# Reordered head transposes, weight splits and top-k rounds around the latent-attention loop

A Trainium2 kernel in raw Bass, reviewed for correctness before it was run.

## The reference

~~~python
import jax, jax.numpy as jnp
from jax import lax
import numpy as np
import math
D_MODEL = 1024
BATCH = 1
SEQ = 512
DEPTH = 1
CHUNK = 64
EPS = 1e-6
N_BRANCH = 2
CONV_DIM = D_MODEL
CONV_WIDTH = 3
SSM_EXPAND = 2
D_SSM = SSM_EXPAND * D_MODEL
SSM_HEAD_DIM = 64
SSM_HEADS = D_SSM // SSM_HEAD_DIM
SSM_GROUPS = 8
SSM_STATE = 128
SSM_CONV_WIDTH = 4
SSM_CONV_DIM = D_SSM + 2 * SSM_GROUPS * SSM_STATE
DT_MIN = 1e-3
DT_MAX = 1e-1
D_FF = 4 * D_MODEL
N_MOD = 6
def proj_sizes():
    return (N_BRANCH * D_MODEL,
            CONV_DIM, CONV_DIM, CONV_DIM,
            D_SSM,
            SSM_CONV_DIM,
            SSM_HEADS)
def rms_norm(x, w):
    xf = x.astype(jnp.float32)
    y = xf * lax.rsqrt(jnp.mean(xf * xf, axis=-1, keepdims=True) + EPS)
    return (y * w.astype(jnp.float32)).astype(x.dtype)
def causal_depthwise_conv(x, w):
    k = w.shape[0]
    return lax.conv_general_dilated(
        x, w[:, None, :].astype(x.dtype), window_strides=(1,), padding=((k - 1, 0),),
        dimension_numbers=('NWC', 'WIO', 'NWC'), feature_group_count=x.shape[-1])
def ssd_scan(x, a, b, c):
    bsz, seqlen, h, p = x.shape
    g, n = b.shape[-2:]
    r = h // g
    nc = seqlen // CHUNK
    def to_chunks(t):
        return jnp.moveaxis(t.reshape(bsz, nc, CHUNK, *t.shape[2:]), 1, 0)
    xs = (to_chunks(x.reshape(bsz, seqlen, g, r, p)),
          to_chunks(a.reshape(bsz, seqlen, g, r)),
          to_chunks(b), to_chunks(c))
    tril = jnp.tril(jnp.ones((CHUNK, CHUNK), dtype=bool))[None, :, :, None, None]
    def step(state, inp):
        xq, aq, bq, cq = inp
        a_cum = jnp.cumsum(aq, axis=1)
        seg = a_cum[:, :, None] - a_cum[:, None, :]
        decay = jnp.exp(jnp.where(tril, seg, -jnp.inf))
        scores = jnp.einsum('btgn,bsgn->btsg', cq, bq)
        y_diag = jnp.einsum('btsg,btsgr,bsgrp->btgrp', scores, decay, xq)
        y_off = jnp.einsum('btgn,bgrpn->btgrp', cq, state) * jnp.exp(a_cum)[..., None]
        to_end = jnp.exp(a_cum[:, -1:] - a_cum)
        new_state = (state * jnp.exp(a_cum[:, -1])[..., None, None]
                     + jnp.einsum('bsgn,bsgr,bsgrp->bgrpn', bq, to_end, xq))
        return new_state, y_diag + y_off
    state0 = jnp.zeros((bsz, g, r, p, n), jnp.float32)
    _, y = lax.scan(step, state0, xs)
    return jnp.moveaxis(y, 0, 1).reshape(bsz, seqlen, h, p)
def mixer_sublayer(u, w_in, conv_w, ssm_conv_w, ssm_conv_b, dt_bias, a_log, d_skip,
                   ssm_norm_w, w_conv_out, w_ssm_out, w_o):
    bsz, seqlen, _ = u.shape
    proj = u @ w_in
    split_at = [int(v) for v in np.cumsum(proj_sizes())[:-1]]
    gl, cb, cc, cx, z, xbc, dt = jnp.split(proj, split_at, axis=-1)
    y_conv = cb * causal_depthwise_conv(cc * cx, conv_w)
    p_conv = y_conv @ w_conv_out
    xbc = jax.nn.silu(causal_depthwise_conv(xbc, ssm_conv_w) + ssm_conv_b.astype(xbc.dtype))
    xbc = xbc.astype(jnp.float32)
    xs, bs, cs = jnp.split(xbc, [D_SSM, D_SSM + SSM_GROUPS * SSM_STATE], axis=-1)
    xs = xs.reshape(bsz, seqlen, SSM_HEADS, SSM_HEAD_DIM)
    bs = bs.reshape(bsz, seqlen, SSM_GROUPS, SSM_STATE)
    cs = cs.reshape(bsz, seqlen, SSM_GROUPS, SSM_STATE)
    dt = jax.nn.softplus(dt.astype(jnp.float32) + dt_bias.astype(jnp.float32))
    a = -jnp.exp(a_log.astype(jnp.float32))
    y = ssd_scan(xs * dt[..., None], dt * a, bs, cs)
    y = y + d_skip.astype(jnp.float32)[:, None] * xs
    y = y.reshape(bsz, seqlen, D_SSM) * jax.nn.silu(z.astype(jnp.float32))
    yg = y.reshape(bsz, seqlen, SSM_GROUPS, D_SSM // SSM_GROUPS)
    yg = yg * lax.rsqrt(jnp.mean(yg * yg, axis=-1, keepdims=True) + EPS)
    y = (yg.reshape(bsz, seqlen, D_SSM) * ssm_norm_w.astype(jnp.float32)).astype(u.dtype)
    p_ssm = y @ w_ssm_out
    g_conv, g_ssm = jnp.split(jax.nn.sigmoid(gl), 2, axis=-1)
    merged = g_conv * p_conv + g_ssm * p_ssm
    return merged @ w_o
def first_inputs(seed: int = 0) -> dict:
    key = jax.random.key(seed)
    ks = jax.random.split(key, 24)
    d_proj = sum(proj_sizes())
    f32 = jnp.float32
    def nrm(k, shape, scale):
        return jax.random.normal(k, shape, f32) * scale
    dt0 = jnp.exp(jax.random.uniform(ks[10], (DEPTH, SSM_HEADS), f32,
                                     np.log(DT_MIN), np.log(DT_MAX)))
    dt_bias = dt0 + jnp.log(-jnp.expm1(-dt0))
    return {
        "x": nrm(ks[0], (BATCH, SEQ, D_MODEL), 1.0),
        "c": nrm(ks[1], (BATCH, D_MODEL), 1.0),
        "w_ada": nrm(ks[2], (DEPTH, D_MODEL, N_MOD * D_MODEL), 0.5 * D_MODEL ** -0.5),
        "b_ada": nrm(ks[3], (DEPTH, N_MOD * D_MODEL), 0.02),
        "ln1": 1.0 + nrm(ks[4], (DEPTH, D_MODEL), 0.1),
        "ln2": 1.0 + nrm(ks[5], (DEPTH, D_MODEL), 0.1),
        "w_in": nrm(ks[6], (DEPTH, D_MODEL, d_proj), D_MODEL ** -0.5),
        "conv_w": nrm(ks[7], (DEPTH, CONV_WIDTH, CONV_DIM), CONV_WIDTH ** -0.5),
        "ssm_conv_w": nrm(ks[8], (DEPTH, SSM_CONV_WIDTH, SSM_CONV_DIM), SSM_CONV_WIDTH ** -0.5),
        "ssm_conv_b": nrm(ks[9], (DEPTH, SSM_CONV_DIM), 0.01),
        "dt_bias": dt_bias,
        "a_log": jnp.log(jax.random.uniform(ks[11], (DEPTH, SSM_HEADS), f32, 1.0, 16.0)),
        "d_skip": 1.0 + nrm(ks[12], (DEPTH, SSM_HEADS), 0.1),
        "ssm_norm_w": 1.0 + nrm(ks[13], (DEPTH, D_SSM), 0.1),
        "w_conv_out": nrm(ks[14], (DEPTH, CONV_DIM, D_MODEL), CONV_DIM ** -0.5),
        "w_ssm_out": nrm(ks[15], (DEPTH, D_SSM, D_MODEL), D_SSM ** -0.5),
        "w_o": nrm(ks[16], (DEPTH, D_MODEL, D_MODEL), D_MODEL ** -0.5),
        "w_up": nrm(ks[17], (DEPTH, D_MODEL, D_FF), D_MODEL ** -0.5),
        "w_down": nrm(ks[18], (DEPTH, D_FF, D_MODEL), D_FF ** -0.5),
        "final_norm": 1.0 + nrm(ks[19], (D_MODEL,), 0.1),
    }
def first_block(x, c, w_ada, b_ada, ln1, ln2, w_in, conv_w, ssm_conv_w, ssm_conv_b,
              dt_bias, a_log, d_skip, ssm_norm_w, w_conv_out, w_ssm_out, w_o,
              w_up, w_down, final_norm):
    bsz = x.shape[0]
    c_act = jax.nn.silu(c)
    for i in range(DEPTH):
        mod = (c_act @ w_ada[i] + b_ada[i]).reshape(bsz, N_MOD, D_MODEL)[:, :, None, :]
        shift1, scale1, gate1 = mod[:, 0], mod[:, 1], mod[:, 2]
        shift2, scale2, gate2 = mod[:, 3], mod[:, 4], mod[:, 5]
        u = rms_norm(x, ln1[i]) * (1.0 + scale1) + shift1
        mix = mixer_sublayer(u, w_in[i], conv_w[i], ssm_conv_w[i], ssm_conv_b[i], dt_bias[i],
                             a_log[i], d_skip[i], ssm_norm_w[i], w_conv_out[i],
                             w_ssm_out[i], w_o[i])
        x = x + gate1 * mix
        u2 = rms_norm(x, ln2[i]) * (1.0 + scale2) + shift2
        hid = jnp.square(jax.nn.relu(u2 @ w_up[i]))
        x = x + gate2 * (hid @ w_down[i])
    return rms_norm(x, final_norm)
N_HEADS_A = 8
HEAD_DIM_A = 64
N_IDX_HEADS = 16
IDX_DIM = 64
TOPK_MAX = 256
N_HEADS_B = 8
QK_NOPE_DIM = 64
QK_ROPE_DIM = 32
V_DIM_B = 64
Q_LORA = 384
KV_LORA = 256
D_MIX = N_HEADS_A * HEAD_DIM_A + N_HEADS_B * V_DIM_B
D_FF_2 = 2816
ROPE_THETA = 10000.0
Q_BLOCK = 128
PROJ_SIZES = (
    N_HEADS_A * HEAD_DIM_A,
    HEAD_DIM_A,
    HEAD_DIM_A,
    N_IDX_HEADS * IDX_DIM,
    IDX_DIM,
    N_IDX_HEADS,
    Q_LORA,
    KV_LORA,
    QK_ROPE_DIM,
)
D_PROJ = sum(PROJ_SIZES)
def rmsnorm(x, g):
    xf = x.astype(jnp.float32)
    y = xf * lax.rsqrt(jnp.mean(xf * xf, axis=-1, keepdims=True) + EPS)
    return (y * g.astype(jnp.float32)).astype(x.dtype)
def swiglu(x, w_gate, w_up, w_down):
    return (jax.nn.silu(x @ w_gate) * (x @ w_up)) @ w_down
def rope_tables(seq_len, dim):
    pos = jnp.arange(seq_len, dtype=jnp.float32)
    inv_freq = ROPE_THETA ** (-jnp.arange(0, dim, 2, dtype=jnp.float32) / dim)
    ang = pos[:, None] * inv_freq[None, :]
    return jnp.cos(ang), jnp.sin(ang)
def apply_rope(x, cos, sin):
    shape = (cos.shape[0],) + (1,) * (x.ndim - 3) + (cos.shape[1],)
    c = cos.reshape(shape)
    s = sin.reshape(shape)
    xf = x.astype(jnp.float32)
    x1, x2 = jnp.split(xf, 2, axis=-1)
    return jnp.concatenate([x1 * c - x2 * s, x1 * s + x2 * c], axis=-1).astype(x.dtype)
def block_slice(a, start):
    return lax.dynamic_slice_in_dim(a, start, Q_BLOCK, axis=1)
def dsa_sparse_attention(q, k, v, q_idx, k_idx, w_idx):
    B, T = q.shape[0], q.shape[1]
    top_k = min(TOPK_MAX, T // 4)
    n_blocks = T // Q_BLOCK
    key_pos = jnp.arange(T)
    scale = HEAD_DIM_A ** -0.5
    idx_scale = (N_IDX_HEADS * IDX_DIM) ** -0.5
    def one_block(i):
        s0 = i * Q_BLOCK
        qb = block_slice(q, s0)
        qib = block_slice(q_idx, s0)
        wb = block_slice(w_idx, s0).astype(jnp.float32) * idx_scale
        qpos = s0 + jnp.arange(Q_BLOCK)
        causal = key_pos[None, :] <= qpos[:, None]
        idx_logits = jnp.einsum('bqhd,bsd->bqhs', qib, k_idx).astype(jnp.float32)
        score = jnp.einsum('bqh,bqhs->bqs', wb, jax.nn.relu(idx_logits))
        score = jnp.where(causal[None], score, -jnp.inf)
        _, sel = lax.top_k(score, top_k)
        valid = sel <= qpos[None, :, None]
        kg = jax.vmap(lambda kb, ib: kb[ib])(k, sel)
        vg = jax.vmap(lambda vb, ib: vb[ib])(v, sel)
        att = jnp.einsum('bqhd,bqkd->bqhk', qb, kg).astype(jnp.float32) * scale
        att = jnp.where(valid[:, :, None, :], att, -jnp.inf)
        p = jax.nn.softmax(att, axis=-1)
        return jnp.einsum('bqhk,bqkd->bqhd', p.astype(vg.dtype), vg)
    out = lax.map(one_block, jnp.arange(n_blocks))
    return jnp.moveaxis(out, 0, 1).reshape(B, T, N_HEADS_A * HEAD_DIM_A)
def mla_attention(c_q, c_kv, k_rope, g_q_lat, g_kv_lat, w_uq, w_ukv, cos_b, sin_b):
    B, T = c_q.shape[0], c_q.shape[1]
    n_blocks = T // Q_BLOCK
    key_pos = jnp.arange(T)
    scale = (QK_NOPE_DIM + QK_ROPE_DIM) ** -0.5
    q = (rmsnorm(c_q, g_q_lat) @ w_uq).reshape(B, T, N_HEADS_B, QK_NOPE_DIM + QK_ROPE_DIM)
    q_nope, q_pe = q[..., :QK_NOPE_DIM], q[..., QK_NOPE_DIM:]
    q_pe = apply_rope(q_pe, cos_b, sin_b)
    kv = (rmsnorm(c_kv, g_kv_lat) @ w_ukv).reshape(B, T, N_HEADS_B, QK_NOPE_DIM + V_DIM_B)
    k_nope, v = kv[..., :QK_NOPE_DIM], kv[..., QK_NOPE_DIM:]
    k_pe = apply_rope(k_rope, cos_b, sin_b)
    def one_block(i):
        s0 = i * Q_BLOCK
        qn = block_slice(q_nope, s0)
        qp = block_slice(q_pe, s0)
        qpos = s0 + jnp.arange(Q_BLOCK)
        causal = key_pos[None, :] <= qpos[:, None]
        s = (jnp.einsum('bqhd,bshd->bhqs', qn, k_nope)
             + jnp.einsum('bqhr,bsr->bhqs', qp, k_pe)).astype(jnp.float32) * scale
        s = jnp.where(causal[None, None], s, -jnp.inf)
        p = jax.nn.softmax(s, axis=-1)
        return jnp.einsum('bhqs,bshd->bqhd', p.astype(v.dtype), v)
    out = lax.map(one_block, jnp.arange(n_blocks))
    return jnp.moveaxis(out, 0, 1).reshape(B, T, N_HEADS_B * V_DIM_B)
def second_inputs(seed: int = 0) -> dict:
    key = jax.random.key(seed)
    ks = jax.random.split(key, 20)
    def w(k, shape, fan_in):
        return jax.random.normal(k, shape, jnp.float32) * (fan_in ** -0.5)
    def gain(k, shape):
        return 1.0 + 0.1 * jax.random.normal(k, shape, jnp.float32)
    L = DEPTH
    return {
        "x": jax.random.normal(ks[0], (BATCH, SEQ, D_MODEL), jnp.float32),
        "g_ffn1": gain(ks[1], (L, D_MODEL)),
        "w1_gate": w(ks[2], (L, D_MODEL, D_FF_2), D_MODEL),
        "w1_up": w(ks[3], (L, D_MODEL, D_FF_2), D_MODEL),
        "w1_down": w(ks[4], (L, D_FF_2, D_MODEL), D_FF_2),
        "g_mix": gain(ks[5], (L, D_MODEL)),
        "w_in": w(ks[6], (L, D_MODEL, D_PROJ), D_MODEL),
        "g_q_lat": gain(ks[7], (L, Q_LORA)),
        "g_kv_lat": gain(ks[8], (L, KV_LORA)),
        "w_uq": w(ks[9], (L, Q_LORA, N_HEADS_B * (QK_NOPE_DIM + QK_ROPE_DIM)), Q_LORA),
        "w_ukv": w(ks[10], (L, KV_LORA, N_HEADS_B * (QK_NOPE_DIM + V_DIM_B)), KV_LORA),
        "w_out": w(ks[11], (L, D_MIX, D_MODEL), D_MIX),
        "g_ffn2": gain(ks[12], (L, D_MODEL)),
        "w2_gate": w(ks[13], (L, D_MODEL, D_FF_2), D_MODEL),
        "w2_up": w(ks[14], (L, D_MODEL, D_FF_2), D_MODEL),
        "w2_down": w(ks[15], (L, D_FF_2, D_MODEL), D_FF_2),
        "g_final": gain(ks[16], (D_MODEL,)),
    }
def second_block(x, g_ffn1, w1_gate, w1_up, w1_down, g_mix, w_in, g_q_lat, g_kv_lat,
              w_uq, w_ukv, w_out, g_ffn2, w2_gate, w2_up, w2_down, g_final):
    B, T, _ = x.shape
    cos_a, sin_a = rope_tables(T, HEAD_DIM_A)
    cos_i, sin_i = rope_tables(T, IDX_DIM)
    cos_b, sin_b = rope_tables(T, QK_ROPE_DIM)
    split_points = [int(v) for v in np.cumsum(PROJ_SIZES)[:-1]]
    for l in range(DEPTH):
        x = x + 0.5 * swiglu(rmsnorm(x, g_ffn1[l]), w1_gate[l], w1_up[l], w1_down[l])
        h = rmsnorm(x, g_mix[l])
        p = h @ w_in[l]
        qa, ka, va, qi, ki, wi, cq, ckv, kr = jnp.split(p, split_points, axis=-1)
        qa = apply_rope(qa.reshape(B, T, N_HEADS_A, HEAD_DIM_A), cos_a, sin_a)
        ka = apply_rope(ka, cos_a, sin_a)
        qi = apply_rope(qi.reshape(B, T, N_IDX_HEADS, IDX_DIM), cos_i, sin_i)
        ki = apply_rope(ki, cos_i, sin_i)
        out_a = dsa_sparse_attention(qa, ka, va, qi, ki, wi)
        out_b = mla_attention(cq, ckv, kr, g_q_lat[l], g_kv_lat[l], w_uq[l], w_ukv[l], cos_b, sin_b)
        x = x + jnp.concatenate([out_a, out_b], axis=-1) @ w_out[l]
        x = x + 0.5 * swiglu(rmsnorm(x, g_ffn2[l]), w2_gate[l], w2_up[l], w2_down[l])
    return rmsnorm(x, g_final)
def setup_inputs(seed=0):
    out = dict(first_inputs(seed))
    for name, value in second_inputs(seed + 1).items():
        if name != "x":
            out[name + "_2"] = value
    return out
def reference(
    x, c, w_ada, b_ada, ln1, ln2, w_in, conv_w, ssm_conv_w, ssm_conv_b, dt_bias, a_log, d_skip,
    ssm_norm_w, w_conv_out, w_ssm_out, w_o, w_up, w_down, final_norm, g_ffn1_2, w1_gate_2,
    w1_up_2, w1_down_2, g_mix_2, w_in_2, g_q_lat_2, g_kv_lat_2, w_uq_2, w_ukv_2, w_out_2,
    g_ffn2_2, w2_gate_2, w2_up_2, w2_down_2, g_final_2,
):
    x = first_block(
        x, c, w_ada, b_ada, ln1, ln2, w_in, conv_w, ssm_conv_w, ssm_conv_b, dt_bias, a_log,
        d_skip, ssm_norm_w, w_conv_out, w_ssm_out, w_o, w_up, w_down, final_norm,
    )
    return second_block(
        x, g_ffn1_2, w1_gate_2, w1_up_2, w1_down_2, g_mix_2, w_in_2, g_q_lat_2, g_kv_lat_2,
        w_uq_2, w_ukv_2, w_out_2, g_ffn2_2, w2_gate_2, w2_up_2, w2_down_2, g_final_2,
    )
_drawn_inputs = setup_inputs
def setup_inputs(seed=0):
    import zlib
    import numpy as np
    out = dict(_drawn_inputs(seed))
    spreads = {}
    factors = {'ssm_conv_b': 8.0,
     'd_skip': 4.972,
     'g_q_lat_2': 5.78,
     'g_kv_lat_2': 3.131,
     'g_ffn2_2': 3.033}
    for name, (base, spread) in spreads.items():
        noise = np.random.default_rng([zlib.crc32(name.encode()), seed]).standard_normal(out[name].shape)
        drawn = base * np.exp(spread * noise) if base else spread * noise
        out[name] = __import__('jax').numpy.asarray(drawn.astype(out[name].dtype))
    for name, factor in factors.items():
        out[name] = (out[name] * factor).astype(out[name].dtype)
    return out
~~~

## The kernel before

This version passed the check below.

Parts that the change does not touch are left out, as marked.

~~~python
from contextlib import ExitStack, contextmanager
import numpy as np
import concourse.bass as bass
from concourse import mybir
F32 = mybir.dt.float32
F32R = mybir.dt.float32r
ALU = mybir.AluOpType
ACT = mybir.ActivationFunctionType
AX_X = mybir.AxisListType.X
P = 128
T = 512
TB = T // P
D = 1024
KB = D // P
UC = 256
UNIT = KB * UC
EPS = 1e-6
NEG = -1e30
TAKEN = -3e38
HEADS, HEAD_DIM = 32, 64
D_SSM = HEADS * HEAD_DIM
GROUPS, STATE = 8, 128
RH = HEADS // GROUPS
GW = RH * HEAD_DIM
CONV_BLOCKS = (D_SSM + 2 * GROUPS * STATE) // P
XB = D_SSM // P
C_GL, C_CB, C_CC, C_CX, C_Z = 0, 2 * D, 3 * D, 4 * D, 5 * D
C_X = C_Z + D_SSM
C_B = C_X + D_SSM
C_C = C_B + GROUPS * STATE
C_DT = C_C + GROUPS * STATE
D_FF = 4 * D
D_FF_2 = 2816
NH, HD = 8, 64
IDX_HEADS = 16
TOPK = 128
ROPE = 32
QH = HD + ROPE
LATB = 5
C_KA, C_QI, C_KI, C_LAT, C_KR = 512, 640, 1664, 1744, 2384
M_VA, M_KI, M_WI, M_KR, M_W = 64, 128, 192, 208, 240
TILES_START = KB
TILES_SCAN = TILES_START + 1 + GROUPS * (6 + 8) + 8
TILES_BEFORE_UP = TILES_SCAN + 8 + 16 + 16 + 8
TILES_BEFORE_MIX2 = TILES_SCAN + 8 + 16 + 16 + 8 + 64 + 68
VECS, VROWS = 24, 77
PAD = 12
HALVES = (slice(0, T // 2), slice(T // 2, T))
OPS_BEFORE_OUT = KB + 2 * GROUPS + 2 * KB
XREADY_END = 8 + 8 + 32 + 8 + 24 + 8 + 24 + 8
NLAT, NALL = 32, 64
STEPS = NALL + 6
B_TURN, B_FIRST, B_EVERY = {32: 4, 33: 5, 34: 6, 37: 7}, 39, 3
OWN = 5
SPLIT_B_HIGH, SPLIT_B_LOW, SPLIT_A_HIGH, SPLIT_A_LOW = 43, 45, 50, 52
Q_PART, Q_ROPE, Q_SPLIT, Q_TURN = (0, 3, 6, 10, 14, 18, 21, 24), (4, 11, 19, 26), 19, 29
A_TURN = {46: 0, 54: 1, 62: 2}
POOL_OF_FOUR = LATB + 2 + 4 * (2 + 12) + 3 * 4
SOFF = {1: 0, 2: 256, 3: 640}
# ... lines 60 to 98 left out
def build(nc, a, out):
    ctx = ExitStack()
    with ctx:
        def sem(name):
            return ctx.enter_context(nc.semaphore(name))
        def fixed(name, shape, dt=F32):
            return ctx.enter_context(nc.sbuf_tensor(name, shape, dt))
# ... lines 106 to 134 left out
        G = [ctx.enter_context(nc.psum_tensor(f"G{b}", [P, T], F32)) for b in range(4)]
        X = [ctx.enter_context(nc.psum_tensor(f"X{b}", [P, T], F32)) for b in range(4)]
        def phase(*specs):
            with ExitStack() as st:
                return [st.enter_context(nc.sbuf_tensor(s[0], s[1], s[2] if len(s) > 2 else F32)) for s in specs]
# ... lines 140 to 155 left out
        DT, AC, EAC, TOEND, EEND, TMP = range(6)
# ... lines 157 to 168 left out
        fraw = [fraw0, fraw1]
        (kF, otok, pT, qF, qaF, kaF, kiF, va, wix, score, tab64, tab32, qtok, rtmp, vt, rl, biasM, rtok, sm1, nmx,
         sums, rec, m8) = after_a(
            "_t", ("kF", [QH, NH, T]), ("otok", [P, TB, D]), ("pT", [P, 2, T]), ("qF", [QH, NH, T]),
            ("qaF", [P, 4, T]), ("kaF", [P, T]), ("kiF", [P, T]), ("va", [P, TB, HD]), ("wix", [P, TB, IDX_HEADS]),
            ("score", [P, 1152]), ("tab64", [P, 2, TB, HD]), ("tab32", [P, 2, TB, ROPE]), ("qtok", [P, TB, 4 * QH]),
            ("rtmp", [P, T]), ("vt", [P, TB, D // 2]), ("rl", [P, 2, T]), ("biasM", [P, T]),
            ("rtok", [P, 2, TB]), ("sm1", [P, 8]), ("nmx", [P, 16]), ("sums", [P, 16]), ("rec", [P, 16]),
# ... lines 177 to 194 left out
        tile_done = sem("tile_done")
        g_free = [sem(f"g_free{b}") for b in range(4)]
        aux_done = sem("aux_done")
        x_free = [sem(f"x_free{b}") for b in range(4)]
        gone = sem("gone")
        dve_step, act_step = sem("dve_step"), sem("act_step")
        vec_ready = sem("vec_ready")
        x_ready = sem("x_ready")
        sq_ready, ss_added, rt_ready = sem("sq_ready"), sem("ss_added"), sem("rt_ready")
        val_ready, val_hi = sem("val_ready"), sem("val_hi")
        act_ready = sem("act_ready")
        ada_acc, ada_used = sem("ada_acc"), sem("ada_used")
        dskip_ready = sem("dskip_ready")
        sg_ready, sg_used = sem("sg_ready"), sem("sg_used")
        c_ready = sem("c_ready")
        gf_ready, fx_ready = sem("gf_ready"), sem("fx_ready")
        gr_ready = sem("gr_ready")
        prep_a, prep_v = sem("prep_a"), sem("prep_v")
        acT_ready = sem("acT_ready")
        pre_ready, cv_ready, xf_ready = sem("pre_ready"), sem("cv_ready"), sem("xf_ready")
        xw_ready = sem("xw_ready")
        seg_ready, exp_ready, m_ready = sem("seg_ready"), sem("exp_ready"), sem("m_ready")
        st_ready, ytok_ready, yf_ready = sem("st_ready"), sem("ytok_ready"), sem("yf_ready")
        act_saved, bc_landed = sem("act_saved"), sem("bc_landed")
        k_ready, fm_ready = sem("k_ready"), sem("fm_ready")
        rl_ready, rl_used = sem("rl_ready"), sem("rl_used")
        lat_ready, lat_sum, lat_done = sem("lat_ready"), sem("lat_sum"), sem("lat_done")
        pool_done = sem("pool_done")
        lg_done, sm_ready, p_ready = sem("lg_done"), sem("sm_ready"), sem("p_ready")
        pT_ready, pv_done, o_ready = sem("pT_ready"), sem("pv_done"), sem("o_ready")
        tab_ready = sem("tab_ready")
        xa_ready, half_done = sem("xa_ready"), sem("half_done")
        xg_ready, r4_ready = sem("xg_ready"), sem("r4_ready")
        first_scaled, second_scaled, out_done = sem("first_scaled"), sem("second_scaled"), sem("out_done")
        acum_dram = nc.dram_tensor("acum_dram", [HEADS, T], F32, kind="Internal").ap()
        def cols(w):
            return w.rearrange("(k p) n -> p k n", p=P)
        w_in, w_conv, w_o = cols(a["w_in"][0]), cols(a["w_conv_out"][0]), cols(a["w_o"][0])
        w_ssm = a["w_ssm_out"][0].rearrange("(g b p) n -> p g b n", p=P, b=2)
        w_up, w_down = cols(a["w_up"][0]), cols(a["w_down"][0])
        w_ada = cols(a["w_ada"][0])
        ffn = [[cols(a[f"w{j}_{n}_2"][0]) for n in ("gate", "up", "down")] for j in (1, 2)]
        w_in2, w_uq, w_ukv, w_out = (cols(a[n][0]) for n in ("w_in_2", "w_uq_2", "w_ukv_2", "w_out_2"))
        def unit(t, k=KB, n=UC):
            return t[:, 0:k * n].rearrange("p (k n) -> p k n", k=k)
        block = ctx.enter_context(nc.Block())
        @block.sync
        def _(sp):
            t = Tallies()
            slot = [0]
            started = [0]
            def load(*pieces, k=KB, n=UC):
# ... lines 247 to 250 left out
                started[0] += 1
                at = 0
                for src in pieces:
                    w = src.shape[-1]
                    dst = unit(raw[s], k, n)[:, :, at:at + w]
                    sp.dma_start(dst, src).then_inc(landed[s], 16)
                    at += w
                t["n"].add()
            def load_ada(buf, dst, unit_no):
# ... lines 260 to 275 left out
            for j in range(4):
                vec(v1[32 * j:32 * j + 32, :], rows(a["ssm_conv_w"][0, j]))
            at = XB
            for name, n in (("ssm_norm_w", 16), ("final_norm", 8), ("g_ffn1_2", 8), ("g_mix_2", 8),
                            ("g_ffn2_2", 8), ("g_final_2", 8), ("g_q_lat_2", 3), ("g_kv_lat_2", 2)):
                v = a[name] if len(a[name].shape) == 1 else a[name][0]
                vec(v3[at:at + n, :], rows(v))
                at += n
            vec(dskip[:], a["d_skip"][0].rearrange("(b r) -> b r", r=2))
            vec(triu[:], a["triu"])
# ... lines 286 to 293 left out
            def scan_turn(g, gemm, ssd, outp):
                if gemm:
                    load(w_in[:, :, bass.ds(C_X + g * GW, GW)])
                early = gemm and ssd and not outp
                if early:
                    load(w_in[:, :, bass.ds(C_B + g * STATE, STATE)], w_in[:, :, bass.ds(C_C + g * STATE, STATE)])
# ... lines 300 to 418 left out
        def _(pe):
            t = Tallies()
            slot = [0]
            def next_unit():
# ... lines 423 to 426 left out
                return s
            def take_g(b):
                used = t[f"g{b}"]
                if used.i is not None or used.now() != 0:
                    pe.wait_ge(g_free[b], used.now())
                used.add()
                return G[b]
# ... lines 434 to 521 left out
            pe.transpose(bank[:, 2 * P:2 * P + VROWS], v3[0:VROWS, :], ident[0:VROWS, 0:VROWS]).then_inc(aux_done, 1)
            def ada_columns(at, acc=badacc):
                b = t["ada"].local % 2
                t["ada"].add()
# ... lines 526 to 747 left out
            for half in range(2):
                for u in range(2):
# ... lines 750 to 752 left out
                    for m in range(2):
                        last = half_tile(pair[u], m, half, unit(weights[0]), unit(weights[1]), ahi, alo,
                                         t["op"] if u + m == 0 else None)
                        if half:
                            last.then_inc(tile_done, 1)
                        elif u == 0 and m == 0:
                            half_sum(0, 1)
                t["op"].add(KB)
# ... lines 761 to 792 left out
            def tok_parts(n=UC, after=None, each=None):
                s = next_unit()
                for half in range(2):
                    bank = take_g(half)
                    for c in range(2):
                        b = 2 * half + c
                        last = tok_part(bank[:, c * UC:c * UC + n], s, b, KB, n, ahi, alo, UC, each if b == 0 else None)
                        if c:
                            last.then_inc(tile_done, 1)
                        if after is not None:
                            after(b)
            def latent_parts(first, k, n, after):
                s = next_unit()
                for b in range(TB):
                    bank = take_g(b % 2)
                    tok_part(bank[:, 0:n], s, b, k, n, lhi[:, first:first + k, :], llo[:, first:first + k, :])\
                        .then_inc(tile_done, 1)
                    after(b)
            def turn_latent(first, n):
                pe.wait_ge(lat_done, 1)
                for j in range(first, first + n):
                    bank = pool()
                    for b in range(TB):
                        last = pe.transpose(bank[:, b * P:(b + 1) * P], lat[:, b, j * P:(j + 1) * P], ident[:])
                    last.then_inc(pool_done, 1)
            def turn_keys():
                t["k"].add(2)
                pe.wait_ge(k_ready, t["k"].now())
                for keys in (kk, qtok[:, :, UC:UC + P]):
                    bank = pool()
                    for b in range(TB):
                        last = pe.transpose(bank[:, b * P:(b + 1) * P], keys[:, b, :], ident[:])
                    last.then_inc(pool_done, 1)
                t["fm"].add(2)
            def turn_heads(n, w):
                t["k"].add()
                pe.wait_ge(k_ready, t["k"].now())
                for j in range(n):
                    bank = pool()
                    for b in range(TB):
                        last = pe.transpose(bank[0:w, b * P:(b + 1) * P], qtok[:, b, j * w:(j + 1) * w], ident[:])
                    last.then_inc(pool_done, 1)
                t["fm"].add(n)
            def index_scores(u, part):
                pe.wait_ge(fm_ready, 4 + 2 * u)
                for n in range(4 * part - 4, 4 * part):
                    j, h, q = score_part(n)
                    rows = slice(h * HD, (h + 1) * HD)
                    w = (q + 1) * P
                    pe.matmul(pool()[:, 0:w], qaF[rows, 2 * (u % 2) + j, q * P:(q + 1) * P], kiF[rows, 0:w],
                              start=True, stop=True).then_inc(pool_done, 1)
            def logits(i):
                h, q, w = item(i)
                if i < 2:
                    pe.wait_ge(g_free[2 + i], t[f"g{2 + i}"].now())
                else:
                    pe.wait_ge(sm_ready, i - 1)
                bank = G[2 + i % 2]
                if i < NLAT:
                    pe.wait_ge(fm_ready, 18 + 8 * (h // 4))
                    lhs, rhs = qF[:, h, q * P:(q + 1) * P], kF[:, h, 0:w]
                else:
                    pe.wait_ge(fm_ready, 28 + 2 * (h // 4))
                    rows = slice(h % 2 * HD, (h % 2 + 1) * HD)
                    lhs, rhs = qaF[rows, h // 2, q * P:(q + 1) * P], kaF[rows, 0:w]
                pe.matmul(bank[:, 0:w], lhs, rhs, start=True, stop=True).then_inc(lg_done, 1)
            def turn_p(i):
# ... lines 860 to 862 left out
                for j in range(q + 1):
                    last = pe.transpose(bank[:, j * P:(j + 1) * P], pw[i % 4][:, j * P:(j + 1) * P], ident[:])
                last.then_inc(pool_done, 1)
            def values(i):
                h, q, _ = item(i)
# ... lines 868 to 870 left out
                for j in range(q + 1):
                    v = vt[:, j, h * HD:(h + 1) * HD] if i < NLAT else va[:, j, :]
                    last = pe.matmul(bank[:, m * HD:(m + 1) * HD], pT[:, i % 2, j * P:(j + 1) * P], v,
                                     start=(j == 0), stop=(j == q))
                last.then_inc(pv_done, 1)
            def attend(i):
                if i < NALL:
                    logits(i)
# ... lines 879 to 887 left out
                pe.wait_ge(ss_added, t["ss"].now())
                for b in range(TB):
                    last = pe.matmul(bank[:, b:b + 1], ss[:, b * P:(b + 1) * P], ones[:, 0:1], start=True, stop=True)
                last.then_inc(aux_done, 1)
            tok_parts(each=t["op"])
            t["op"].add(KB)
            tok_parts(after=row_sums)
            tok_parts(P)
            tok_parts(M_W)
            def after_first(b):
                if b < 3:
                    turn_latent(2 * b, 2 if b < 2 else 1)
                else:
                    turn_keys()
            tok_parts(after=after_first)
            for u in range(3):
                tok_parts(after=lambda b: index_scores(u, b) if b else turn_heads(2, P))
            operand(LATB)
            latent_parts(0, 3, 4 * QH, lambda b: index_scores(3, b) if b else turn_heads(2, P))
            latent_parts(3, 2, T, lambda b: turn_heads(4, QH) if b == 1 else None)
            latent_parts(0, 3, 4 * QH, lambda b: turn_heads(4, QH) if b == 1 else None)
            latent_parts(3, 2, T, lambda b: turn_heads(4, QH) if b == 1 else None)
            assert t["pool"].local == POOL_OF_FOUR
            def after_qa(b):
                if t["at"].now() == 0:
                    turn_heads(4, QH)
                elif t["at"].now() == Q_PART[4]:
                    turn_heads(2, P)
                t["part"].add()
                end = (*Q_PART, NLAT)[t["part"].now()]
                while t["at"].now() < end:
                    if t["at"].now() == Q_TURN:
                        turn_heads(2, P)
                    attend(t["at"].now())
                    t["at"].add()
            tok_parts(after=after_qa)
            tok_parts(after=after_qa)
            def turn_block(q):
                pe.wait_ge(o_ready, NH // 2 + 1 + q)
                bank = pool()
                for k in range(4):
                    last = pe.transpose(bank[:, k * P:(k + 1) * P], otok[:, q, k * P:(k + 1) * P], ident[:])
                last.then_inc(pool_done, 1)
            def out_tile(k0, m):
                if m % 4 == 0:
                    t["os"].base = next_unit()
                fm_tile(t["os"].base, m % 4, ahi[:, k0:k0 + 4, :], alo[:, k0:k0 + 4, :], 4, T, m % 2)
            for i in range(t["at"].now(), STEPS):
                attend(i)
                if i in B_TURN:
                    k = B_TURN[i]
                    pe.wait_ge(o_ready, k - 3)
                    bank = pool()
                    for b in range(TB):
                        last = pe.transpose(bank[:, b * P:(b + 1) * P], otok[:, b, k * P:(k + 1) * P], ident[:])
                    last.then_inc(pool_done, 1)
                if i == B_FIRST:
                    operand(4)
                m, rest = divmod(i - B_FIRST, B_EVERY)
                if 0 <= m < KB and rest == 0:
                    out_tile(4, m)
                if i in A_TURN:
# ... lines 950 to 956 left out
        def _(act):
            t = Tallies()
            slot = [0]
            def split_next(loads=1, aside=None, more=0):
# ... lines 961 to 963 left out
                act.wait_ge(landed[s], t[f"land{s}"].now())
                if aside is not None:
                    act.activation(aside[:], raw[s][:], ACT.Copy).then_inc(hi_split, 1)
                    return
                if s or t["tile"].i is not None or t["tile"].now():
                    act.wait_ge(tile_done, t["tile"].now(more))
                act.activation(whi[s][:], raw[s][:], ACT.Copy).then_inc(hi_split, 1)
            def tile():
                t["tile"].add()
# ... lines 973 to 992 left out
            def high(dst, src, bias=None):
                t["val"].add()
                act.wait_ge(val_ready, t["val"].now())
                if bias is None:
                    act.activation(dst, src, ACT.Copy).then_inc(val_hi, 1)
                else:
                    act.activation(dst, src, ACT.Identity, bias=bias).then_inc(val_hi, 1)
# ... lines 1000 to 1017 left out
            def copy_x(k):
                tile()
                t["x"].add()
                act.activation(xT[:, k, :], G[k % 4][:], ACT.Copy).then_inc(x_ready, 1)
                act.wait_ge(x_ready, t["x"].now())
                act.sem_inc(g_free[k % 4], 1)
# ... lines 1024 to 1031 left out
            for k in range(KB):
                act.wait_ge(xn_done, k + 1)
                act.activation(xn[k], G[k % 4][:], ACT.Copy).then_inc(g_free[k % 4], 1)
            t["aux"].add(2)
            t["land0"].add(16)
            act.wait_ge(landed[0], 16)
            slot[0] = 1
            act.activation(whi[0][:, 0:KB * HEADS], raw[0][:, 0:KB * HEADS], ACT.Copy).then_inc(hi_split, 1)
            slot[0] = 0
            t["land1"].add(16)
            act.wait_ge(landed[1], 16)
            act.activation(whi[1][:, 0:UNIT // 2], raw[1][:, 0:UNIT // 2], ACT.Copy).then_inc(first_hi, 1)
            act.activation(whi[1][:, UNIT // 2:UNIT], raw[1][:, UNIT // 2:UNIT], ACT.Copy).then_inc(hi_split, 1)
            act.wait_ge(coef_ready, 1)
            for k in range(KB):
# ... lines 1047 to 1053 left out
            tile()
            act.activation(ss[0:HEADS, :], G[0][0:HEADS, :], ACT.Copy).then_inc(dt_ready, 1)
            act.wait_ge(dt_ready, 1)
            act.sem_inc(g_free[0], 1)
# ... lines 1058 to 1069 left out
            def conv_in(b, m, blk):
# ... lines 1071 to 1073 left out
                t["pre"].add()
                act.activation(pre[:, m, 3:3 + T], G[b][:], ACT.Copy).then_inc(pre_ready, 1)
                act.wait_ge(pre_ready, t["pre"].now())
                act.sem_inc(g_free[b], 1)
# ... lines 1078 to 1104 left out
            def scan_turn(g, gemm, ssd, outp, s=None):
# ... lines 1106 to 1137 left out
                if gemm:
                    for m in range(2):
                        tile()
                        act.activation(zs[:, m, :], G[2 * s + m][:], ACT.Silu).then_inc(g_free[2 * s + m], 1)
                    for b in range(4):
                        t["cv"].add()
# ... lines 1144 to 1148 left out
            aux()
            act.activation(acT[0:HEADS, :], X[2][0:HEADS, :], ACT.Copy).then_inc(acT_ready, 1)
            act.wait_ge(prep_v, 4)
            act.activation(dts[:, EAC], X[0][:, 0:P].rearrange("p (c h) -> p c h", c=TB), ACT.Exp)
# ... lines 1153 to 1221 left out
            def half_square(k, half):
# ... lines 1223 to 1225 left out
                else:
                    act.wait_ge(xa_ready, k - 3)
                act.wait_ge(ss_added, t["ss"].now(k + 2 if half and k > 5 else k - 2))
                square(k, HALVES[half])
            def half_root(bank, half):
# ... lines 1231 to 1296 left out
            def swiglu(hid, loads_after=1, last=False, twice=False):
# ... lines 1298 to 1362 left out
                def half_out(first):
                    for b in range(first, first + 2):
                        act.activation(xout[:, b, 0:T], X[b][:], ACT.Copy).then_inc(x_free[b], 1)
                slab(4, first=True)
                slab(4)
                t["x"].add(2 * KB)
                slab(3, loads_after, last)
            swiglu(hhi, twice=True)
            def fm(dst, w=P):
                b = pooled()
                t["fm"].add()
                act.activation(dst, X[b][0:w, :], ACT.Copy).then_inc(fm_ready, 1)
                act.wait_ge(fm_ready, t["fm"].now())
                act.sem_inc(x_free[b], 1)
            def pooled():
                b = pool_bank(t["pool"].local)
                t["pool"].add()
                act.wait_ge(pool_done, t["pool"].now())
                return b
            def index_relus(part):
                for n in range(4 * part - 4, 4 * part):
# ... lines 1384 to 1390 left out
                    act.sem_inc(x_free[b], 1)
            def attend(i):
                if i < NALL:
                    w = item(i)[2]
# ... lines 1395 to 1397 left out
                if 2 <= i < NALL + 2:
                    w = item(i - 2)[2]
                    b = pooled()
                    if i >= 4:
                        act.wait_ge(pv_done, i - 3)
                    act.activation(pT[:, i % 2, 0:w], X[b][:, 0:w], ACT.Copy).then_inc(pT_ready, 1)
                    act.wait_ge(pT_ready, i - 1)
                    act.sem_inc(x_free[b], 1)
# ... lines 1406 to 1411 left out
            for u in range(3):
# ... lines 1413 to 1419 left out
                for half in range(2):
                    tile()
                    link(act.activation(lat[:, 2 * half:2 * half + 2, u * UC:u * UC + w],
                                        G[half][:].rearrange("p (b n) -> p b n", b=2)[:, :, 0:w], ACT.Copy))
                    act.sem_inc(g_free[half], 1)
            unit()
            act.wait_ge(tab_ready, 1)
            for b in range(TB):
                link(act.activation(sq[:, 0, 0:384], lat[:, b, 0:384], ACT.Square, scale=rtok[:, 0, b:b + 1],
                                    accum_out=sm1[:, b:b + 1]))
                link(act.activation(sq[:, 0, 0:256], lat[:, b, 384:640], ACT.Square, scale=rtok[:, 0, b:b + 1],
                                    accum_out=sm1[:, 4 + b:5 + b]))
            link(act.activation(sm1[:, 0:4], sm1[:, 0:4], ACT.Sqrt, bias=epsT[:], scale=1.0 / 384))
            act.activation(sm1[:, 4:8], sm1[:, 4:8], ACT.Sqrt, bias=epsT[:], scale=1.0 / 256).then_inc(lat_ready, 1)
            t["tile"].add(2)
            unit()
            latent_highs(0, 4)
            latent_highs(4, 1)
            fm(kaF[:])
            fm(kiF[:])
            t["tile"].add(2)
            for u in range(4):
                unit()
                for j in range(2):
                    fm(qaF[:, 2 * (u % 2) + j, :])
                for part in range(1, TB):
                    index_relus(part)
                t["tile"].add(2 if u < 3 else 4)
            for u in range(3):
                unit()
                for j in range(4):
                    fm((kF if u == 1 else qF)[:, 4 * (u // 2) + j, :], QH)
                t["tile"].add(4)
            unit()
            for j in range(4):
                fm(kF[:, 4 + j, :], QH)
            for i in range(NLAT):
                if i == Q_PART[4]:
                    for j in range(2):
                        fm(qaF[:, j, :])
                if i == Q_SPLIT:
                    t["tile"].add(2)
                    unit()
                if i == Q_TURN:
                    for j in range(2):
                        fm(qaF[:, 2 + j, :])
                attend(i)
            t["tile"].add(2)
            def block_highs(q):
                b = pooled()
                act.activation(ahi[:, 0:4, q * P:(q + 1) * P], X[b][:].rearrange("p (k n) -> p k n", k=4), ACT.Copy)\
                    .then_inc(val_hi, 1)
            for i in range(2 * 16, STEPS):
                attend(i)
                if i in B_TURN:
                    if i == NLAT:
                        act.wait_ge(tile_done, t["tile"].now())
                    b = pooled()
                    act.activation(ahi[:, B_TURN[i], :], X[b][:], ACT.Copy).then_inc(val_hi, 1)
                if i == SPLIT_B_HIGH:
                    unit()
                if i == SPLIT_A_HIGH:
                    t["tile"].add(4)
                    unit()
                    t["tile"].add(4)
                if i in A_TURN:
                    block_highs(A_TURN[i])
            block_highs(3)
            for u in range(2):
                unit()
                t["tile"].add(4)
# ... lines 1491 to 1509 left out
        def _(dve):
# ... lines 1511 to 1513 left out
            def unit(last=False, aside=None):
                s = slot[0]
                if aside is not None:
                    slot[0] ^= 1
                    t["hi"].add()
                    dve.wait_ge(hi_split, t["hi"].now())
                    tt(aside[1][:], raw[s][:], r32(aside[0][:]), ALU.subtract).then_inc(lo_split, 1)
                elif not last:
                    slot[0] ^= 1
                    t["hi"].add()
# ... lines 1524 to 1536 left out
            def signal(ins, s, name, free=None):
                t[name].add()
                ins.then_inc(s, 1)
                if free is not None:
                    dve.wait_ge(s, t[name].now())
                    dve.sem_inc(free, 1)
# ... lines 1543 to 1718 left out
            def add_group(so, between):
                for m in range(KB):
                    tile()
                    tt(pacc[:, m, :], pacc[:, m, :], G[(2 * so + m) % 4][:], ALU.add).then_inc(g_free[(2 * so + m) % 4], 1)
                    between(m)
            def state_parts(q, between):
# ... lines 1725 to 2218 left out
            def turned(n):
                t["pool"].add(n)
                t["fm"].add(n)
                dve.wait_ge(fm_ready, t["fm"].now())
            def index_sums(u, part):
                for n in range(4 * part - 4, 4 * part):
# ... lines 2225 to 2261 left out
            def key_block(u, b):
                tile()
                src = G[b % 2][:].rearrange("p (h d) -> p h d", h=4)
                dve.tensor_copy(heads96(b)[:, :, 0:HD], src[:, :, 0:HD])
                dve.tensor_copy(heads96(b)[:, :, HD:QH], krt[:, b, :].unsqueeze(1).broadcast_to([P, 4, ROPE]))
                link(dve.tensor_copy(vt[:, b, 4 * HD * u:4 * HD * (u + 1)].rearrange("p (h d) -> p h d", h=4),
                                     src[:, :, HD:2 * HD]))
                dve.sem_inc(g_free[b % 2], 1)
            def search():
                dve.wait_ge(rl_used, t["rl"].now())
# ... lines 2272 to 2280 left out
            rounds = search()
            def some_rounds(n):
                for _ in range(n):
                    next(rounds, None)
            def blocks_turned(n):
                t["pool"].add(n)
                t["fm"].add(n)
                dve.wait_ge(pool_done, t["pool"].now())
            for u in range(2):
                unit()
                if u:
                    some_rounds(1)
                    blocks_turned(4)
                else:
                    turned(2)
                for b in range(TB):
                    query_block(b)
                    if u == 0 and b:
                        index_sums(3, b)
                dve.sem_inc(k_ready, 1)
                if u:
                    unit()
                    some_rounds(1)
                blocks_turned(4)
                for b in range(TB):
                    key_block(u, b)
                    if u == 0 and b == 1:
                        unit()
                dve.sem_inc(k_ready, 1)
            def heads_out(g):
                b, at = 2 + g % 2, 4 * (g % 4)
                dve.wait_ge(p_ready, 4 * g + 4)
                link(dve.reciprocal(rec[:, at:at + 4], sums[:, at:at + 4]))
                dve.wait_ge(pv_done, 4 * g + 4)
                if g < NH:
                    dst = otok[:, :, D // 2 + g * HD:D // 2 + (g + 1) * HD]
                else:
                    dst = otok[:, (g - NH) // 2, g % 2 * UC:(g % 2 + 1) * UC].rearrange("p (h d) -> p h d", h=4)
                link(tt(dst, X[b][:, 0:UC].rearrange("p (m d) -> p m d", m=4),
                        rec[:, at:at + 4].unsqueeze(2).broadcast_to([P, 4, HD]), ALU.mult))
                dve.sem_inc(x_free[b], 1)
                if g % 2:
                    dve.sem_inc(o_ready, 1)
            def attend(i):
                if i < NALL:
                    _, q, w = item(i)
                    if i < NLAT:
                        scale, mask = QH ** -0.5, biasM[:, T - w:T]
                    else:
                        scale, mask = HD ** -0.5, score[:, SOFF[q]:SOFF[q] + w] if q else nmask[:]
                    dve.wait_ge(lg_done, i + 1)
                    if i >= 4:
                        dve.wait_ge(pT_ready, i - 3)
                    dve.tensor_tensor_reduce(pw[i % 4][:, 0:w], G[2 + i % 2][:, 0:w], mask, -scale, 3e38, ALU.add, ALU.min,
                                             nmx[:, i % 16:i % 16 + 1]).then_inc(sm_ready, 1)
                if 2 <= i < NALL + 2:
                    t["pool"].add()
                if i >= 8 and i % 4 == 0:
                    heads_out(i // 4 - 2)
            unit()
            for i in range(NLAT):
                attend(i)
                if i in Q_ROPE:
                    if i == Q_ROPE[0]:
                        turned(4)
                    if i == Q_ROPE[2]:
                        turned(2)
                    rope_half(Q_ROPE.index(i) % 2)
                    if i in Q_ROPE[1::2]:
                        dve.sem_inc(k_ready, 1)
                elif i == Q_SPLIT + 3:
                    unit()
                else:
                    some_rounds(2 if i == NLAT - 1 else 1)
            t["pool"].add(2)
            def block_low(q):
                b = pool_bank(t["pool"].local)
                t["pool"].add()
                t["vhi"].add()
                dve.wait_ge(val_hi, t["vhi"].now())
                cut = slice(q * P, (q + 1) * P)
                signal(tt(alo[:, 0:4, cut], X[b][:].rearrange("p (k n) -> p k n", k=4), r32(ahi[:, 0:4, cut]),
                          ALU.subtract), act_ready, "op", x_free[b])
            def out_tile(m, final):
                tile()
                ins = stt(xT[:, m, :], G[m % 2][:], 1.0, xT[:, m, :], ALU.mult, ALU.add)
                if final:
                    signal(ins, x_ready, "x", g_free[m % 2])
                else:
                    link(ins)
                    dve.sem_inc(g_free[m % 2], 1)
            for i in range(2 * 16, STEPS):
                if i == NLAT + 24:
                    some_rounds(3 * TOPK // 8 + 1)
                attend(i)
                if i in (36, 38) or i > 38 and i not in (SPLIT_B_LOW, SPLIT_A_LOW):
                    some_rounds(1)
                m, rest = divmod(i - 1 - B_FIRST, B_EVERY)
                if 0 <= m < KB and rest == 0:
                    out_tile(m, False)
                if i in B_TURN:
                    k = B_TURN[i]
                    b = pool_bank(t["pool"].local)
                    t["pool"].add()
                    t["vhi"].add()
                    dve.wait_ge(val_hi, t["vhi"].now())
                    signal(tt(alo[:, k, :], X[b][:], r32(ahi[:, k, :]), ALU.subtract), act_ready, "op", x_free[b])
                if i in (SPLIT_B_LOW, SPLIT_A_LOW):
                    unit()
                if i in A_TURN:
                    block_low(A_TURN[i])
            block_low(3)
            for u in range(2):
                unit()
                for m in range(4 * u, 4 * u + 4):
                    out_tile(m, True)
                    stream(hhi, hlo, gf2T, m)
            swiglu((ahi, alo), last=True)
INPUTS = ("x", "c", "w_ada", "b_ada", "ln1", "ln2", "w_in", "conv_w", "ssm_conv_w", "ssm_conv_b", "dt_bias",
          "a_log", "d_skip", "ssm_norm_w", "w_conv_out", "w_ssm_out", "w_o", "w_up", "w_down", "final_norm",
# ... lines 2401 to 2418 left out
def kernel(**inputs):
# ... lines 2420 to 2424 left out
    for name, value in {**given, **constants()}.items():
        value = np.ascontiguousarray(value)
        arrays[f"in_{name}"] = value
        aps[name] = nc.dram_tensor(f"in_{name}", value.shape, mybir.dt.from_np(value.dtype), kind="ExternalInput").ap()
    out = nc.dram_tensor("out_x", (1, T, D), F32, kind="ExternalOutput").ap()
# ... lines 2430 to 2433 left out
~~~

## The change

The change moves work that delayed the first attention steps to places inside the loop of 32 latent items. The transposes of the last four key heads now come just before item 2, and the split of the second query weight unit comes at items 6 (high) and 8 (low). The last two query transposes leave the two-bank pool that the probability transposes need: they use banks G[0] and G[1], idle by then, with their own semaphore `own_turned`. The selection rounds on the vector engine are spread again to suit the new timing.

~~~diff
--- before.py
+++ after.py
@@ -218,9 +218,9 @@
         act_saved, bc_landed = sem("act_saved"), sem("bc_landed")
         k_ready, fm_ready = sem("k_ready"), sem("fm_ready")
         rl_ready, rl_used = sem("rl_ready"), sem("rl_used")
         lat_ready, lat_sum, lat_done = sem("lat_ready"), sem("lat_sum"), sem("lat_done")
-        pool_done = sem("pool_done")
+        pool_done, own_turned = sem("pool_done"), sem("own_turned")
         lg_done, sm_ready, p_ready = sem("lg_done"), sem("sm_ready"), sem("p_ready")
         pT_ready, pv_done, o_ready = sem("pT_ready"), sem("pv_done"), sem("o_ready")
         tab_ready = sem("tab_ready")
         xa_ready, half_done = sem("xa_ready"), sem("half_done")
@@ -823,16 +823,16 @@
                     for b in range(TB):
                         last = pe.transpose(bank[:, b * P:(b + 1) * P], keys[:, b, :], ident[:])
                     last.then_inc(pool_done, 1)
                 t["fm"].add(2)
-            def turn_heads(n, w):
+            def turn_heads(n, w, own=False):
                 t["k"].add()
                 pe.wait_ge(k_ready, t["k"].now())
                 for j in range(n):
-                    bank = pool()
+                    bank = take_g(j) if own else pool()
                     for b in range(TB):
                         last = pe.transpose(bank[0:w, b * P:(b + 1) * P], qtok[:, b, j * w:(j + 1) * w], ident[:])
-                    last.then_inc(pool_done, 1)
+                    last.then_inc(own_turned if own else pool_done, 1)
                 t["fm"].add(n)
             def index_scores(u, part):
                 pe.wait_ge(fm_ready, 4 + 2 * u)
                 for n in range(4 * part - 4, 4 * part):
@@ -908,17 +908,17 @@
             latent_parts(0, 3, 4 * QH, lambda b: turn_heads(4, QH) if b == 1 else None)
             latent_parts(3, 2, T, lambda b: turn_heads(4, QH) if b == 1 else None)
             assert t["pool"].local == POOL_OF_FOUR
             def after_qa(b):
-                if t["at"].now() == 0:
-                    turn_heads(4, QH)
-                elif t["at"].now() == Q_PART[4]:
+                if t["at"].now() == Q_PART[4]:
                     turn_heads(2, P)
                 t["part"].add()
                 end = (*Q_PART, NLAT)[t["part"].now()]
                 while t["at"].now() < end:
+                    if t["at"].now() == 2:
+                        turn_heads(4, QH)
                     if t["at"].now() == Q_TURN:
-                        turn_heads(2, P)
+                        turn_heads(2, P, own=True)
                     attend(t["at"].now())
                     t["at"].add()
             tok_parts(after=after_qa)
             tok_parts(after=after_qa)
@@ -1449,22 +1449,28 @@
                 unit()
                 for j in range(4):
                     fm((kF if u == 1 else qF)[:, 4 * (u // 2) + j, :], QH)
                 t["tile"].add(4)
-            unit()
-            for j in range(4):
-                fm(kF[:, 4 + j, :], QH)
             for i in range(NLAT):
+                if i == 2:
+                    for j in range(4):
+                        fm(kF[:, 4 + j, :], QH)
+                if i == 6:
+                    unit()
                 if i == Q_PART[4]:
                     for j in range(2):
                         fm(qaF[:, j, :])
                 if i == Q_SPLIT:
                     t["tile"].add(2)
                     unit()
+                attend(i)
                 if i == Q_TURN:
                     for j in range(2):
-                        fm(qaF[:, 2 + j, :])
-                attend(i)
+                        act.wait_ge(own_turned, j + 1)
+                        t["fm"].add()
+                        act.activation(qaF[:, 2 + j, :], G[j][:], ACT.Copy).then_inc(fm_ready, 1)
+                        act.wait_ge(fm_ready, t["fm"].now())
+                        act.sem_inc(g_free[j], 1)
             t["tile"].add(2)
             def block_highs(q):
                 b = pooled()
                 act.activation(ahi[:, 0:4, q * P:(q + 1) * P], X[b][:].rearrange("p (k n) -> p k n", k=4), ACT.Copy)\
@@ -2336,9 +2342,8 @@
                 if 2 <= i < NALL + 2:
                     t["pool"].add()
                 if i >= 8 and i % 4 == 0:
                     heads_out(i // 4 - 2)
-            unit()
             for i in range(NLAT):
                 attend(i)
                 if i in Q_ROPE:
                     if i == Q_ROPE[0]:
@@ -2347,13 +2352,12 @@
                         turned(2)
                     rope_half(Q_ROPE.index(i) % 2)
                     if i in Q_ROPE[1::2]:
                         dve.sem_inc(k_ready, 1)
-                elif i == Q_SPLIT + 3:
+                elif i in (8, Q_SPLIT + 3):
                     unit()
-                else:
-                    some_rounds(2 if i == NLAT - 1 else 1)
-            t["pool"].add(2)
+                elif i not in (27, 28):
+                    some_rounds(1)
             def block_low(q):
                 b = pool_bank(t["pool"].local)
                 t["pool"].add()
                 t["vhi"].add()
@@ -2372,9 +2376,9 @@
             for i in range(2 * 16, STEPS):
                 if i == NLAT + 24:
                     some_rounds(3 * TOPK // 8 + 1)
                 attend(i)
-                if i in (36, 38) or i > 38 and i not in (SPLIT_B_LOW, SPLIT_A_LOW):
+                if i in (34, 36, 37, 38) or i > 38 and i not in (SPLIT_B_LOW, SPLIT_A_LOW):
                     some_rounds(1)
                 m, rest = divmod(i - 1 - B_FIRST, B_EVERY)
                 if 0 <= m < KB and rest == 0:
                     out_tile(m, False)
~~~

## The check

The check is the build for the chip, then a run in the instruction-level simulator with its race detector on. The run must end, and the outputs must be finite and agree with the reference within bounds. The ways it can end:

A. it passes
B. a data race: two accesses to the same memory (SBUF, PSUM or DRAM) that nothing orders, a PSUM bank conflict among them
C. a semaphore race: a wait that different increments can meet, or an increment or clear that is not ordered with a wait and can change what the wait sees
D. deadlock or hang: instructions wait on each other for ever, whether the build finds the cycle, the simulator stops, or the run times out
E. NaN or inf turns up in an output or on the way
F. wrong values: finite, but they differ from the reference by more than the check allows
G. a read of memory that was never written or still holds another tile's data, or an access out of bounds
H. the build refuses the kernel: no space, an operand or instruction that the hardware rules do not allow, or a check of the builder such as low-precision accumulation
I. the chip stops the program with an error

## The review, before the run

**Pool order.** The X pool works only if PE, ACT and DVE count the same allocations. Five plus 2 plus 56 plus 12 gives 75, which the assert still checks.
- PE then takes four at `t["at"].now() == 2`, before `attend(2)` issues the first `turn_p`. ACT runs its four `fm` calls at `i == 2`, before its own `attend(2)`.
- The pair at item 14 precedes `attend(14)` on both engines.
- From 75 to the end of the loop PE has 4+2+30, ACT has 4+2+30, and DVE has `turned(4)`, `turned(2)` and 30. DVE's removed `t["pool"].add(2)` matches the pair that left the pool, so `pool_bank` agrees in `B_TURN` and `block_low`.

**fm_ready.** Before the loop ACT has made 2+8+12 = 22 increments. Items 0 to 15 need 18. `kF` 4–7 bring 26 at ACT item 2, and heads 4–7 first need 26 at item 16. `qaF` 0–1 bring 28 and the own pair brings 30. The later waits `28 + 2 * (h // 4)` still name the right copies.

**Cycle around item 2.** PE's four transposes need X banks that ACT frees at item 2. ACT needs only `attend(0)` and `attend(1)` of PE and DVE, both issued earlier. DVE waits for `fm_ready` 26 at item 4 (`Q_ROPE[0]`), after `attend(4)`. PE's items 3–5 do not wait for that rope. `qtok` is therefore not overwritten before its transposes finish. `values` reads `vt` only after the moved `k_ready` wait.

**Weight units.** The moved unit is the second query unit, which goes into the slot of the last latent unit.
- ACT's `tile` tally already includes that unit's four tiles, and `Q_SPLIT` still adds two for the first query unit.
- PE asks for the moved unit only after item 13. ACT splits its high part at 6 and DVE its low part at 8.
- Neither split depends on anything PE does after 13. The order of units, and so the slot toggles, is unchanged on both engines.

**G[0] and G[1].** The last earlier readers are `rope_half` at DVE items 19 and 26.
- `take_g(j)` waits for their `g_free`, and the `k_ready` wait covers the rope at 26.
- PE has issued items through 28 before it waits, so DVE can reach 26.
- ACT waits for `own_turned` j+1, copies, waits for its own `fm_ready`, then increments `g_free[j]`. The next users are the output tiles from item 39, whose `take_g` count includes this use.
- DVE and ACT both increment `g_free`, but PE's waits and `own_turned` separate the two increments, so no wait has two possible sources.
- `tile_done` is not touched, so no tile tally shifts.

**Item 29.** PE transposes, then runs `attend(29)`. ACT runs `attend(29)` first and copies afterwards. PE's `attend(29)` does not need those copies, so no cycle arises. Old `qaF` 2–3 held index queries. Their last matmuls were drained by `index_relus` long before.

**Selection rounds.** This is the place that deserves the least trust, because no semaphore guards a late round: DVE would simply read an unfinished mask.
- The body of `search` is not shown. The flush of 3·16+1 calls before item 56 points to 16 rounds per block in the order q = 1, 2, 3.
- The old count before item 40 was 2+28+3 = 33.
- The new count is 2 before the loop. The loop gives 24, skipping 4, 8, 11, 19, 22, 26, 27 and 28. Items 34, 36, 37, 38 and 39 give 5. The total is 31.
- Block 1 is read from item 40 and needs at most 17. Block 2 is read from item 48 and needs at most 33; by then 38 have run.
- Block 3 is read from item 56, after the flush has exhausted the generator.

**Rest.** The copy from G[j] is [128, 512] float32 on both sides, and ACT may read PSUM. The transposes write the same layout as in the pool, and the arithmetic does not change. Early `attend(0)` writes to `pw` are ordered behind PE's latent matmuls through `lg_done`. What remains is some aliasing or ordering in the hidden lines that relied on DVE's former wait before the loop.

A 88%, B 4%, C 2%, D 3%, E 0.5%, F 1.5%, G 0.5%, H 0.4%, I 0.1%

Forecast: A.

## The result

The version passed the check. It also gave the right result on a Trainium2 chip.

## An earlier try

An earlier version of this change deadlocked:

~~~text
DeadlockException: Deadlock detected!
simulate(): machine quiescent with 30 timeline(s) still parked — deadlock:
  core 0 I-11732: parked on DeviceAcquire { device: Engine { engine: Activation, component: WAIT_STAGE }, role: OTHER, parts: DeviceParts { mask: 65535, mode: 0 } }
  core 0 I-11732: parked on SemWait { wait: SyncWait { sync_type: semaphore, id: 181, ant_name: Some("sm_ready"), wait_mode: sem_ge_imm, wait_value: Some(1), wait_reg: None }, receive_overhead_ns: 8 }
  core 0 I-11734: parked on DeviceAcquire { device: Engine { engine: Activation, component: WAIT_STAGE }, role: OTHER, parts: DeviceParts { mask: 65535, mode: 0 } }
  core 0 I-11736: parked on DeviceAcquire { device: Engine { engine: Activation, component: WAIT_STAGE }, role: OTHER, parts: DeviceParts { mask: 65535, mode: 0 } }
  core 0 I-11738: parked on DeviceAcquire { device: Engine { engine: Activation, component: WAIT_STAGE }, role: OTHER, parts: DeviceParts { mask: 65535, mode: 0 } }
  core 0 I-15417: parked on SemWait { wait: SyncWait { sync_type: semaphore, id: 180, ant_name: Some("lg_done"), wait_mode: sem_ge_imm, wait_value: Some(1), wait_reg: None }, receive_overhead_ns: 7 }
[cut]
~~~

From that version to this one:

~~~diff
--- before.py
+++ after.py
@@ -903,25 +903,25 @@
             for u in range(3):
                 tok_parts(after=lambda b: index_scores(u, b) if b else turn_heads(2, P))
             operand(LATB)
             latent_parts(0, 3, 4 * QH, lambda b: index_scores(3, b) if b else turn_heads(2, P))
             latent_parts(3, 2, T, lambda b: turn_heads(4, QH) if b == 1 else None)
             latent_parts(0, 3, 4 * QH, lambda b: turn_heads(4, QH) if b == 1 else None)
             latent_parts(3, 2, T, lambda b: turn_heads(4, QH) if b == 1 else None)
             assert t["pool"].local == POOL_OF_FOUR
             def after_qa(b):
-                if t["at"].now() == 0:
-                    turn_heads(4, QH)
-                elif t["at"].now() == Q_PART[4]:
+                if t["at"].now() == Q_PART[4]:
                     turn_heads(2, P)
                 t["part"].add()
                 end = (*Q_PART, NLAT)[t["part"].now()]
                 while t["at"].now() < end:
+                    if t["at"].now() == 2:
+                        turn_heads(4, QH)
                     if t["at"].now() == Q_TURN:
                         turn_heads(2, P, own=True)
                     attend(t["at"].now())
                     t["at"].add()
             tok_parts(after=after_qa)
             tok_parts(after=after_qa)
             def turn_block(q):
                 pe.wait_ge(o_ready, NH // 2 + 1 + q)
                 bank = pool()
~~~

## Which parts matter

Each of these was run through the same check:

- the change without its part at lines 1463 to 2340 (from `if i == Q_TURN:`) of the kernel before: deadlocked ("DeadlockException: Deadlock detected! / simulate(): machine quiescent with 31 timeline(s) still parked — deadlock: /   core 0 I-11732: parked on DeviceAcquire { device: Engine { engine: Activation, component: WAIT_STAGE }, role: OTHER, parts: DeviceParts { mask: 65535, mode: 0 } }")

## Why

The riskiest place is the start of the item loop, and the earlier try decides it. That try already had the ACT and DVE code of this version. It differed only on PE, where `turn_heads(4, QH)` still ran at `t["at"].now() == 0`, before `attend(0)`.

In code order, PE stood at its four transposes, ahead of the first `logits`. ACT stood at `attend(0)`, ahead of the `fm(kF[:, 4 + j, :], QH)` calls that it makes only at `i == 2`. DVE stood at `attend(0)`.

The printout shows waits on `sm_ready` 1 and `lg_done` 1. `sm_ready` comes from DVE's `attend(0)`, which first waits for `lg_done`. `lg_done` comes from PE's `logits(0)`, behind the transposes. To close the ring, PE must wait for X banks that ACT frees at item 2. PE's own line is cut, and `pool()` and `pool_bank` are not printed. Had four banks been free, PE would have gone on to `logits(0)`, so the hang itself points to fewer.

This version issues the transposes at `t["at"].now() == 2`. `lg_done` 1 and 2 are then already on their way. DVE can answer, ACT can finish items 0 and 1, and its four copies drain the banks while PE fills them. By the same reasoning, item 1 would still hang, because ACT's `attend(1)` needs `logits(1)`. At item 3, PE's `attend(2)` would draw from the pool before the heads while ACT expects the heads first. Neither was run.

The second sensitive place is DVE's weight split. Without the part from `if i == Q_TURN:` to line 2340, the run deadlocked. That part contains the removal of DVE's `unit()` before its loop. With it back, DVE waits for a high split that ACT now makes at `i == 6`, while ACT's `attend(0)` waits for DVE's `attend(0)` behind that `unit()`. The printed line parks the same number, I-11732, that waited for `sm_ready` in the earlier try. That fits, but the rest of the printout is not shown.

The same variant also lacks ACT's waits on `own_turned`, so it would have been wrong at item 29 too. The run does not test that half alone.

In the full version, ACT splits at 6 and DVE at 8. PE first needs that unit after item 13, since `Q_PART[4]` is 14 and the second `tok_parts` begins there.

The pair on G[0] and G[1] holds because every step is ordered:
- PE takes the bank through `take_g(j)`.
- ACT waits for `own_turned` at `j + 1`.
- ACT waits for its own `fm_ready` and only then runs `act.sem_inc(g_free[j], 1)`.

PE and ACT both moved the pair out of the pool, and DVE dropped `t["pool"].add(2)`. Leaving that add in would have put DVE's pool tally two allocations ahead (not run); in a rotation of two banks the bank could still come out the same, and `pool_bank` is not printed.

`fm_ready` stands at 22 before the loop and reaches 26 at item 2. It reaches 28 at item 14 and 30 at item 29. Logits need 26 from item 16 and at least 28 from item 32, so the later copies are early enough.

The selection rounds come to 2 before the loop, 24 in it, and 5 at items 34 and 36 to 39. That is 31 before item 40. The passing values agree with this being enough. The body of `search` is not printed, so the spare margin is not settled.

## On a chip

A simulator run follows one modelled timing, with the race detector as a check on accesses that nothing orders; here the version also gave the right result on a Trainium2 chip. For G[0] and G[1], the Trainium skill, "PSUM — Partial Sum Buffer", says that two engines in one bank and quadrant at once raise an error and can corrupt data. The `own_turned` and `g_free` waits in the code keep PE and ACT apart there.

## The review in hindsight

The forecast was right. The step that decided it was "Cycle around item 2", with "ACT needs only `attend(0)` and `attend(1)` of PE and DVE, both issued earlier." That condition is what the earlier try broke.

Two smaller points remain. The review gave the least trust to the selection rounds, for the stated reason that no semaphore guards them, while the earlier try hung at the start of the item loop and the run with a part left out fits the same place. It also checked the moved split for tallies and unit order, but its waits only against PE ("Neither split depends on anything PE does after 13"). It did not say that DVE's removed `unit()` had to go once ACT's split sat behind `attend(0)`. The run with a part left out agrees that this removal is needed.

One link in its prose is loose: "`qtok` is therefore not overwritten" follows a sentence about items 3–5. The actual order comes from `turned(4)` at `Q_ROPE[0]`, which waits for `fm_ready` before the rope.

## What to carry to other kernels

When a drain such as a PSUM copy moves later on one engine, find everything that engine waits for before it, directly or through another engine. The producer must have issued its own share of that before it asks for more banks than are free. Move the matching steps of every engine together: a split left ahead of the loop on one engine, while its partner moved inside, fits the hang shown when that part was left out. When an allocation leaves a shared rotation, change the tally on every engine that counts it.
